# Pool and convolution token mixer followed by a top-4 mixture-of-experts layer

A Trainium2 kernel in raw Bass, and a series of changes to it. Each change is traced through the code, then its result is given.

The kernel normalises and mixes 264 tokens, routes each to four of 32 experts, and handles the experts as items of 64 slots in up to five rounds. For each item the tensor engine multiplies the gathered tokens `XgT` by the gate and up weights into `PS` banks 0 and 1, gathers the next item into bank 5, turns the gate, up and `pick_gate` blocks, and multiplies by the down weights into bank 4. Between these steps it scatters the preceding item's result `yb` through `spread` into banks 6 and 7, three row blocks per item, and the vector engine adds each block to `Y`. The scalar engine copies banks 0, 4 and 5 to SBUF and computes the sigmoid, while the sync engine streams weights into two rings. Counting semaphores, with thresholds computed from the item number i or the pair number, order these accesses.

## The inputs

The reference program's inputs, by name, type and shape:

~~~text
x_prompt: float32 [1, 256, 1024]
x_sample: float32 [8, 1, 1024]
state_pool: float32 [1, 8, 15, 512]
state_conv: float32 [1, 8, 2, 512]
meta_tokens: float32 [16, 1024]
g_mix: float32 [1, 1024]
w_in: float32 [1, 1024, 4096]
w_pool_grp: float32 [1, 4, 128, 128]
pool_scale: float32 [1, 512]
w_pool_up: float32 [1, 512, 1024]
w_conv: float32 [1, 3, 512]
w_conv_out: float32 [1, 512, 1024]
w_o: float32 [1, 1024, 1024]
g_ffn: float32 [1, 1024]
w_router: float32 [1, 1024, 32]
b_router: float32 [1, 32]
w_gu: float32 [1, 32, 1024, 2048]
b_gu: float32 [1, 32, 2048]
w_down: float32 [1, 32, 1024, 1024]
b_down: float32 [1, 32, 1024]
g_final: float32 [1024]
~~~

## The kernel

This version passes the check below. Parts that the changes do not touch are left out, as marked.

~~~python
from contextlib import ExitStack
import concourse.bass as bass
from concourse import mybir
ALU = mybir.AluOpType
ACT = mybir.ActivationFunctionType
AXX = mybir.AxisListType.X
F32 = mybir.dt.float32
I32 = mybir.dt.int32
U32 = mybir.dt.uint32
P = 128
D = 1024
KT = D // P
HALF = 512
CH = HALF // P
META, PROMPT, SAMPLE = 16, 256, 8
TOK = PROMPT + SAMPLE
COLS = META + TOK
NT = 3
WINDOWS = (2, 4, 8, 16)
PBUF, CBUF, CW = 15, 2, 3
E, TOPK = 32, 4
SLOTS = 64
ROUNDS = -(-TOK // SLOTS)
ITEMS = ROUNDS * E
LIMIT, ALPHA, EPS = 7.0, 1.702, 1e-5
NCHUNK = 32
def build(nc, x_prompt, x_sample, state_pool, state_conv, meta_tokens, g_mix, w_in, w_pool_grp, pool_scale,
          w_pool_up, w_conv, w_conv_out, w_o, g_ffn, w_router, b_router, w_gu, b_gu, w_down, b_down, g_final,
          y_prompt, y_sample, new_pool_prompt, new_conv_prompt, new_pool_sample, new_conv_sample):
    with ExitStack() as ctx:
        def sb(name, shape, dt=F32):
            return ctx.enter_context(nc.sbuf_tensor(name, shape, dt))
        def sem(name):
            return ctx.enter_context(nc.semaphore(name))
        gu_ring = sb("gu_ring", [P, 2 * KT, 2 * D])
        down_ring = sb("down_ring", [P, KT, D])
        Y = sb("Y", [P, NT, D])
        XN = sb("XN", [P, NT, D])
# ... lines 39 to 53 left out
        PS = ctx.enter_context(nc.psum_tensor("PS", [P, 8, HALF], F32))
# ... lines 55 to 86 left out
        rt = 4480
        def route(n):
            nonlocal rt
            rt += n
            assert rt <= 6656
            return low[:, rt - n:rt]
# ... lines 93 to 103 left out
        G = route(NT * E).rearrange("p (t e) -> p t e", e=E)
        pos1 = route(NT * E).rearrange("p (t e) -> p t e", e=E)
        GT = route(TOK)
# ... lines 107 to 140 left out
        samp_staged = sem("samp_staged")
        resid = sem("resid")
        x2_turned = sem("x2_turned")
        x2_kept = sem("x2_kept")
        logits_done = sem("logits_done")
        shifted = sem("shifted")
        exped = sem("exped")
        mask_ready = sem("mask_ready")
        ranks = sem("ranks")
        gt_turned = sem("gt_turned")
        gt_kept = sem("gt_kept")
        bd_done = sem("bd_done")
        rounds_ready = sem("rounds_ready")
        stored = sem("stored")
        gu_landed = [sem(f"gu_landed{s}") for s in range(2 * KT)]
        down_landed = [sem(f"down_landed{q}") for q in range(CH)]
        gu_used = sem("gu_used")
        down_used = sem("down_used")
        pick_ready = sem("pick_ready")
        pick_gate_ready = sem("pick_gate_ready")
        gathered = sem("gathered")
        xg_ready = sem("xg_ready")
        spread_turned = sem("spread_turned")
        spread_ready = sem("spread_ready")
        gate_kept = sem("gate_kept")
        up_kept = sem("up_kept")
        gate_turned = sem("gate_turned")
        up_turned = sem("up_turned")
# ... lines 169 to 175 left out
        act_ready = sem("act_ready")
        yb_ready = sem("yb_ready")
        scattered = sem("scattered")
        added = sem("added")
        gfin_landed = sem("gfin_landed")
        fin = sem("fin")
        block = ctx.enter_context(nc.Block())
        def z_evacuated(pe, n):
            if n < 12:
                pe.wait_ge(z_kept, n + 1)
            elif n < 16:
                pe.wait_ge(cv_done, n - 11)
            else:
                pe.wait_ge(z_kept, n - 3)
        @block.sync
        def _(sp):
            for n in range(16):
                if n == 8:
# ... lines 194 to 202 left out
            sp.dma_start(conv_out, w_conv_out[0].rearrange("(k p) n -> p k n", p=P)).then_inc(convout_landed, 16)
            def load_gu(e, parity, k, dynamic):
                src = w_gu[0, bass.ds(e, 1), k * P:(k + 1) * P, :].rearrange("a p n -> (a p) n") if dynamic \
                    else w_gu[0, e, k * P:(k + 1) * P, :]
                sp.dma_start(gu_ring[:, KT * parity + k, :], src).then_inc(gu_landed[KT * parity + k], 16)
            def load_down(e, q, dynamic):
                src = w_down[0, bass.ds(e, 1), 2 * q * P:(2 * q + 2) * P, :].rearrange("a (k p) n -> p (a k) n", p=P) \
                    if dynamic else w_down[0, e, 2 * q * P:(2 * q + 2) * P, :].rearrange("(k p) n -> p k n", p=P)
                sp.dma_start(down_ring[:, 2 * q:2 * q + 2, :], src).then_inc(down_landed[q], 16)
# ... lines 212 to 222 left out
            for k in range(KT):
                load_gu(1, 1, k, False)
            def item_down(i, e):
                for q in range(CH):
                    sp.wait_ge(down_used, 4 * i + (q - 3))
                    load_down(e, q, True)
            def item_gu(i, e, parity):
                for k in range(KT):
                    sp.wait_ge(gu_used, 8 * i + (k - 15))
                    load_gu(e, parity, k, True)
            with sp.Fori(0, E // 2 - 1) as pair:
# ... lines 234 to 244 left out
            with sp.If(rounds > 1):
                with sp.Fori(1, rounds) as r:
                    with sp.Fori(0, E // 2) as pair:
                        for u in range(2):
# ... lines 249 to 251 left out
                            item_down(i, eu)
            sp.wait_ge(gathered, rounds * E + 1)
            sp.dma_start(XN[:, 0, :], g_final.rearrange("(a n) -> a n", a=1).to_broadcast([P, D])
                         ).then_inc(gfin_landed, 16)
# ... lines 256 to 261 left out
        @block.gpsimd
        def _(pool):
            nc.gpsimd.memset(ident[:], 0.0).then_inc(consts, 1)
            nc.gpsimd.memset(below, 1.0).then_inc(consts, 1)
            nc.gpsimd.memset(table[:], -1.0).then_inc(consts, 1)
            nc.gpsimd.iota(scr_a.bitcast(I32)[:, 0:SLOTS], pattern=[[1, SLOTS]], base=0,
                           channel_multiplier=0).then_inc(consts, 1)
            pool.wait_ge(consts, 4)
            nc.gpsimd.affine_select(out=ident[:], in_=ident[:], compare_op=ALU.not_equal, fill=1.0, base=0,
                                    pattern=[[-1, P]], channel_multiplier=1).then_inc(consts, 1)
            nc.gpsimd.affine_select(out=below, in_=below, compare_op=ALU.is_gt, fill=0.0, base=0,
                                    pattern=[[1, P]], channel_multiplier=-1).then_inc(consts, 1)
            nc.gpsimd.tensor_copy(slot_no[:], scr_a.bitcast(I32)[:, 0:SLOTS]).then_inc(consts, 1)
        @block.scalar
        def _(act):
# ... lines 277 to 289 left out
            act.dma_start(new_conv_sample[0, :, 0:CBUF - 1, :], state_conv[0, :, 1:CBUF, :]).then_inc(stored, 16)
            def sum_squares(t, rows, squares):
                nc.scalar.activation(squares, Y[rows, t, :], ACT.Square,
                                     accum_out=stat[rows, 0, t:t + 1]).then_inc(squared, 1)
# ... lines 294 to 300 left out
            for n in range(12):
                dst, cols = ((uT, COLS), (cT, COLS), (bT, TOK))[n // 4]
                act.wait_ge(z_done, n + 1)
                nc.scalar.activation(dst[:, n % 4, :], PS[:, n % 4, 0:cols], ACT.Copy).then_inc(z_kept, 1)
            for n in range(16, 32):
                act.wait_ge(z_done, n + 1)
                nc.scalar.activation(gatesT[:, n - 16, :], PS[:, n % 4, 0:TOK], ACT.Sigmoid).then_inc(z_kept, 1)
                if n == 19:
                    act.wait_ge(tails_turned, 2)
                    nc.scalar.activation(tail_u[0:PBUF + SAMPLE, :], PS[0:PBUF + SAMPLE, 5, :],
                                         ACT.Copy).then_inc(tails_kept, 1)
                    nc.scalar.activation(tail_cv[0:CBUF + SAMPLE, :], PS[0:CBUF + SAMPLE, 6, :],
                                         ACT.Copy).then_inc(tails_kept, 1)
                    act.wait_ge(tails_kept, 2)
                    act.dma_start(new_pool_prompt[0, 0], tail_u[0:PBUF, :]).then_inc(stored, 16)
# ... lines 316 to 327 left out
            for q in range(4):
                nc.scalar.activation(samp_stage[:, 256 * q:256 * q + 256], PS[32 * q:32 * q + SAMPLE, 4, 0:256],
                                     ACT.Copy).then_inc(samp_staged, 1)
            for t in range(NT):
                act.wait_ge(resid, t + 1)
                rows = slice(0, P if t < 2 else SAMPLE)
                sum_squares(t, rows, XN[rows, t, :])
            act.wait_ge(normed, 5)
            nc.scalar.activation(stat[:, 2, :], stat[:, 1, :], ACT.Sqrt).then_inc(rooted, 1)
            act.wait_ge(stored, 16 * 6)
            for t in range(NT):
                act.wait_ge(x2_turned, t + 1)
                if t < 2:
                    for q in range(2):
                        bank = (5 + 2 * t + q) % 8
                        nc.scalar.activation(xn2T[:, 4 * q:4 * q + 4, P * t:P * t + P],
                                             PS[:, bank, :].rearrange("p (k t) -> p k t", k=4),
                                             ACT.Copy).then_inc(x2_kept, 1)
                else:
                    nc.scalar.activation(xn2T[:, :, 2 * P:TOK],
                                         PS[:, 1, 0:KT * SAMPLE].rearrange("p (k t) -> p k t", k=KT),
                                         ACT.Copy).then_inc(x2_kept, 1)
            act.wait_ge(shifted, 1)
            nc.scalar.activation(ex, ex, ACT.Exp).then_inc(exped, 1)
            act.wait_ge(gt_turned, 1)
            nc.scalar.activation(GT[0:E, :], PS[0:E, 4, 0:TOK], ACT.Copy).then_inc(gt_kept, 1)
            def keep_gathered(count):
                act.wait_ge(gathered, count)
                nc.scalar.activation(XgT[:].rearrange("p k s -> p (k s)"), PS[:, 5, :], ACT.Copy).then_inc(xg_ready, 1)
            keep_gathered(1)
            act.wait_ge(rounds_ready, 2)
            rounds = act.value_load(rounds_sb[0:1, 0:1], min_val=1, max_val=ROUNDS)
            with act.Fori(0, rounds * E) as i:
                act.wait_ge(gu_used, 8 * i + 8)
                nc.scalar.activation(hgu[:, 0:HALF], PS[:, 0, :], ACT.Copy).then_inc(gate_kept, 1)
                keep_gathered(i + 2)
                act.wait_ge(spread_turned, i + 1)
                nc.scalar.activation(spread[:].rearrange("p t s -> p (t s)"), PS[:, 4, 0:NT * P],
                                     ACT.Copy).then_inc(spread_ready, 1)
                act.wait_ge(g_ready, i + 1)
                nc.scalar.activation(sig, hgu[:, 0:HALF], ACT.Sigmoid, scale=ALPHA).then_inc(sig_ready, 1)
                act.wait_ge(down_used, 4 * i + 4)
                nc.scalar.activation(yb[:], PS[:, 4, :], ACT.Copy).then_inc(yb_ready, 1)
            for t in range(NT):
                act.wait_ge(added, rounds * (3 * E) + (t + 4))
                rows = slice(0, P if t < 2 else SAMPLE)
                sum_squares(t, rows, XN[rows, t, :] if t else work[:, 0:D])
            act.wait_ge(normed, 9)
            nc.scalar.activation(stat[:, 2, :], stat[:, 1, :], ACT.Sqrt).then_inc(rooted, 1)
        @block.tensor
        def _(pe):
            mm = nc.tensor.matmul
            pe.wait_ge(consts, 7)
            pe.wait_ge(rows_landed, 96)
            nc.tensor.transpose(PS[:, 4, 0:24], param_rows, ident[0:24, 0:24]).then_inc(rows_turned, 1)
            for c in range(16):
                last = nc.tensor.transpose(PS[:, 5, E * c:E * c + E], bgu_rows[:, P * c:P * c + P], ident[0:E, 0:E])
            last.then_inc(rows_turned, 1)
            n = SAMPLE * PBUF
# ... lines 387 to 394 left out
            for t in range(NT):
                pe.wait_ge(normed, 2 + t)
                rows = P if t < 2 else SAMPLE + META
                for k in range(KT):
                    out = PS[:, 2 * t + k // 4, P * (k % 4):P * (k % 4) + P] if t < 2 else PS[:, 4, rows * k:rows * k + rows]
                    last = nc.tensor.transpose(out, XN[0:rows, t, P * k:P * k + P], ident[0:rows, 0:rows])
                last.then_inc(x_turned, 1)
            pe.wait_ge(h_ready, 6)
            for n in range(NCHUNK):
                lo = 0 if n < 8 or 12 <= n < 16 else META
                b = n // 2
                if n % 2 == 0:
# ... lines 407 to 459 left out
            for t in range(NT):
                pe.wait_ge(normed, 6 + t)
                rows = P if t < 2 else SAMPLE
                for k in range(KT):
                    bank = (5 + 2 * t + k // 4) % 8
                    out = PS[:, bank, P * (k % 4):P * (k % 4) + P] if t < 2 else PS[:, 1, rows * k:rows * k + rows]
                    last = nc.tensor.transpose(out, XN[0:rows, t, P * k:P * k + P], ident[0:rows, 0:rows])
                last.then_inc(x2_turned, 1)
            for t in range(NT):
                pe.wait_ge(x2_kept, (2, 4, 5)[t])
                rows = P if t < 2 else SAMPLE
                for k in range(KT):
                    last = mm(PS[0:rows, 2, E * t:E * t + E], xn2T[:, k, P * t:P * t + rows], wr[:, k, :],
# ... lines 473 to 475 left out
            for t in range(NT):
                for s in range(t + 1):
                    mm(PS[:, 3, E * t:E * t + E], below if s == t else ones, mask[:, s, :],
                       start=(s == 0), stop=(s == t))
            for s in range(NT):
# ... lines 481 to 483 left out
            for t in range(NT):
                rows = P if t < 2 else SAMPLE
                last = nc.tensor.transpose(PS[0:E, 4, P * t:P * t + rows], G[0:rows, t, :], ident[0:rows, 0:rows])
            last.then_inc(gt_turned, 1)
            def gather():
                for k in range(KT):
                    for t in range(NT):
                        last = mm(PS[:, 5, SLOTS * k:SLOTS * k + SLOTS], XN[:, t, P * k:P * k + P], pick[:, t, :],
                                  start=(t == 0), stop=(t == NT - 1))
                last.then_inc(gathered, 1)
            def scatter(t):
                for h in range(2):
                    last = mm(PS[:, 6 + h, :], spread[SLOTS * h:SLOTS * h + SLOTS, t, :],
                              yb[SLOTS * h:SLOTS * h + SLOTS, :], start=True, stop=True)
                last.then_inc(scattered, 1)
            pe.wait_ge(pick_ready, 1)
            gather()
            pe.wait_ge(gt_kept, 1)
            for t in range(NT):
                rows = P if t < 2 else SAMPLE
                if t:
                    pe.wait_ge(added, t)
                for h in range(2):
                    last = mm(PS[0:rows, 6 + h, :], GT[0:E, P * t:P * t + rows],
                              bdown_rows[:, HALF * h:HALF * h + HALF], start=True, stop=True)
                last.then_inc(bd_done, 1)
            pe.wait_ge(added, 3)
            pe.wait_ge(rounds_ready, 2)
            rounds = pe.value_load(rounds_sb[0:1, 0:1], min_val=1, max_val=ROUNDS)
            with pe.Fori(0, rounds * (E // 2)) as pair:
                for u in range(2):
                    i = 2 * pair + u
                    pe.wait_ge(xg_ready, i + 1)
                    for k in range(KT):
                        pe.wait_ge(gu_landed[KT * u + k], 16 * pair + 16)
                        w = gu_ring[:, KT * u + k, :]
                        for b in range(2):
                            for h in range(2):
                                last = mm(PS[SLOTS * h:SLOTS * h + SLOTS, b, :], XgT[:, k, :],
                                          w[:, D * b + HALF * h:D * b + HALF * h + HALF],
                                          start=(k == 0), stop=(k == KT - 1))
                        last.then_inc(gu_used, 1)
                        if k in (2, 5):
                            if k == 2:
                                pe.wait_ge(yb_ready, i + 1)
                            pe.wait_ge(added, 3 * i + (k // 3 + 3))
                            scatter(k // 3)
                    pe.wait_ge(pick_ready, i + 2)
                    gather()
                    pe.wait_ge(gate_kept, i + 1)
                    for j in range(CH):
                        last = nc.tensor.transpose(PS[:, 2, P * j:P * j + P], hgu[:, P * j:P * j + P], ident[:])
                    last.then_inc(gate_turned, 1)
                    pe.wait_ge(up_kept, i + 1)
                    for j in range(CH):
                        last = nc.tensor.transpose(PS[:, 3, P * j:P * j + P], hgu[:, HALF + P * j:HALF + P * j + P],
                                                   ident[:])
                    last.then_inc(up_turned, 1)
                    pe.wait_ge(added, 3 * i + 5)
                    scatter(2)
                    pe.wait_ge(pick_gate_ready, i + 1)
                    for t in range(NT):
                        last = nc.tensor.transpose(PS[:, 4, P * t:P * t + P], pick_gate[:, t, :], ident[:])
                    last.then_inc(spread_turned, 1)
                    pe.wait_ge(spread_ready, i + 1)
                    pe.wait_ge(act_ready, i + 1)
                    for f in range(KT):
                        if f % 2 == 0:
                            pe.wait_ge(down_landed[f // 2], 16 * i + 16)
                        for h in range(2):
                            last = mm(PS[SLOTS * h:SLOTS * h + SLOTS, 4, :], actT[:, f % 4, f // 4, :],
                                      down_ring[:, f, HALF * h:HALF * h + HALF], start=(f == 0), stop=(f == KT - 1))
                        if f % 2:
                            last.then_inc(down_used, 1)
            pe.wait_ge(yb_ready, rounds * E + 1)
            for t in range(NT):
                pe.wait_ge(added, rounds * (3 * E) + (t + 3))
                scatter(t)
        @block.vector
        def _(v):
            tt, ts, stt = nc.vector.tensor_tensor, nc.vector.tensor_scalar, nc.vector.scalar_tensor_tensor
            count = [0]
            def step(ins):
                count[0] += 1
                ins.then_inc(dve, 1)
                v.wait_ge(dve, count[0])
            def mark(ins):
                count[0] += 1
                ins.then_inc(dve, 1)
            def done():
                v.wait_ge(dve, count[0])
            mark(nc.vector.memset(stat[:], 1.0))
            mark(nc.vector.memset(XN[:, 2, :], 0.0))
            mark(nc.vector.memset(spread[:], 0.0))
            nc.vector.memset(yb[:], 0.0).then_inc(yb_ready, 1)
            v.wait_ge(rows_turned, 4)
            nc.vector.tensor_copy(params[:], PS[:, 4, 0:24]).then_inc(rows_kept, 1)
            for b in range(2):
                nc.vector.tensor_copy(bias_gu[:, :, b, :, :].rearrange("p e j h -> p h j e"),
                                      PS[:, 5, 256 * b:256 * b + 256].rearrange("p (h j e) -> p h j e", h=2, j=CH)
                                      ).then_inc(rows_kept, 1)
            v.wait_ge(consts, 7)
            nc.vector.tensor_copy(poolT, PS[:, 6, 0:480].rearrange("p (c b r) -> p c b r", c=CH, r=PBUF)
                                  ).then_inc(rows_kept, 1)
            nc.vector.tensor_copy(convT, PS[:, 7, 0:64].rearrange("p (c b r) -> p c b r", c=CH, r=CBUF)
                                  ).then_inc(rows_kept, 1)
            def rstd(n, base):
                v.wait_ge(squared, NT * n + NT)
                done()
                ts(stat[:, 1, :], stat[:, 0, :], 1.0 / D, EPS, ALU.mult, ALU.add).then_inc(normed, 1)
                v.wait_ge(rooted, n + 1)
                step(nc.vector.reciprocal(stat[:, 3, :], stat[:, 2, :]))
            rstd(0, 0)
            for t in range(NT):
                rows = slice(0, P if t < 2 else SAMPLE + META)
                ts(XN[rows, t, :], Y[rows, t, :], stat[rows, 3, t:t + 1], None, ALU.mult).then_inc(normed, 1)
            v.wait_ge(rows_kept, 1)
            for t in range(NT):
                v.wait_ge(x_turned, t + 1)
                if t < 2:
                    for q in range(2):
                        tt(hT[:, 4 * q:4 * q + 4, META + P * t:META + P * t + P],
                           PS[:, 2 * t + q, :].rearrange("p (k t) -> p k t", k=4),
                           params[:, 4 * q:4 * q + 4].unsqueeze(2).to_broadcast([P, 4, P]), ALU.mult).then_inc(h_ready, 1)
                else:
                    src = PS[:, 4, 0:KT * (SAMPLE + META)].rearrange("p (k t) -> p k t", k=KT)
                    tt(hT[:, :, COLS - SAMPLE:COLS], src[:, :, 0:SAMPLE],
# ... lines 611 to 616 left out
            for g, w in enumerate(WINDOWS):
                src, span, bufs = uT[:, g, :], 1, [scr_a, scr_b]
                while span < w:
                    dst = bufs[0]
                    lo = 2 * span - 1
                    step(tt(dst[:, lo:end], src[:, lo:end], src[:, lo - span:end - span], ALU.add))
                    src, span, bufs = dst, 2 * span, bufs[::-1]
                stt(pmT[:, g, 0:PROMPT], src[:, META:end], 1.0 / w, uT[:, g, META:end], ALU.mult,
                    ALU.subtract).then_inc(dve, 1)
                count[0] += 1
                done()
                step(nc.vector.tensor_reduce(scr_a[:, 0:SAMPLE], poolT[:, g, :, PBUF + 1 - w:PBUF], AXX, ALU.add))
                step(tt(scr_a[:, 0:SAMPLE], scr_a[:, 0:SAMPLE], uT[:, g, end:COLS], ALU.add))
                stt(pmT[:, g, PROMPT:TOK], scr_a[:, 0:SAMPLE], 1.0 / w, uT[:, g, end:COLS], ALU.mult,
# ... lines 631 to 653 left out
            for m in range(KT):
                v.wait_ge(branches, m + 1)
                mark(tt(mT[:, m, :], PS[:, 4 + 2 * (m % 2), 0:TOK], gatesT[:, m, :], ALU.mult))
                step(tt(scr_a[:, 0:TOK], PS[:, 5 + 2 * (m % 2), 0:TOK], gatesT[:, KT + m, :], ALU.mult))
                tt(mT[:, m, :], mT[:, m, :], scr_a[:, 0:TOK], ALU.add).then_inc(mixed, 1)
                v.wait_ge(mixed, m + 1)
            for t in range(2):
                v.wait_ge(wo_done, 2 * t + 2)
                tt(Y[:, t, :].rearrange("p (h n) -> p h n", h=2), PS[:, 2 * t:2 * t + 2, :],
                   Y[:, t, :].rearrange("p (h n) -> p h n", h=2), ALU.add).then_inc(resid, 1)
            v.wait_ge(samp_staged, 4)
            tt(Y[0:SAMPLE, 2, :], samp_stage, Y[0:SAMPLE, 2, :], ALU.add).then_inc(resid, 1)
            mark(nc.vector.memset(ones, 1.0))
            mark(nc.vector.memset(logits, 0.0))
# ... lines 668 to 684 left out
            for t in range(NT):
                mark(nc.vector.max(top[:, t, :], logits[:, t, :]))
            done()
            tt(ex, top[:, :, 0:TOPK], top[:, :, 0:1].to_broadcast([P, NT, TOPK]), ALU.subtract).then_inc(shifted, 1)
            for t in range(NT):
                mark(nc.vector.max_index(topi[:, t, :].bitcast(U32), top[:, t, :], logits[:, t, :]))
            done()
            step(nc.vector.tensor_copy(topf, topi.bitcast(U32)))
            for t in range(NT):
                mark(tt(hot[:, t, :, :], slot_no[:, 0:E].unsqueeze(1).to_broadcast([P, TOPK, E]),
                        topf[:, t, 0:TOPK].unsqueeze(2).to_broadcast([P, TOPK, E]), ALU.is_equal))
            done()
            step(nc.vector.tensor_reduce(mask, hot.rearrange("p t k e -> p t e k"), AXX, ALU.add))
            tt(mask, mask, valid.unsqueeze(2).to_broadcast([P, NT, E]), ALU.mult).then_inc(mask_ready, 1)
            v.wait_ge(exped, 1)
            step(nc.vector.tensor_reduce(exs, ex, AXX, ALU.add))
            step(nc.vector.reciprocal(exs, exs))
            step(tt(ex, ex, exs.unsqueeze(2).to_broadcast([P, NT, TOPK]), ALU.mult))
            for t in range(NT):
                mark(tt(hotg[:, t, :, :], hot[:, t, :, :], ex[:, t, :].unsqueeze(2).to_broadcast([P, TOPK, E]),
                        ALU.mult))
            done()
            nc.vector.tensor_reduce(G, hotg.rearrange("p t k e -> p t e k"), AXX, ALU.add).then_inc(mask_ready, 1)
            v.wait_ge(mask_ready, 2)
            v.wait_ge(ranks, 1)
            step(stt(pos1, PS[:, 3, 0:NT * E].rearrange("p (t e) -> p t e", e=E), 1.0, mask, ALU.add, ALU.mult))
            for r in range(ROUNDS):
                mark(ts(table[:, E * r:E * r + E, 0:NT].rearrange("p e t -> p t e"), pos1, -1.0 - SLOTS * r, None,
                        ALU.add))
                mark(nc.vector.tensor_copy(table[:, E * r:E * r + E, NT:2 * NT].rearrange("p e t -> p t e"), G))
            done()
            step(nc.vector.tensor_reduce(most, PS[:, 3, NT * E:NT * E + E], AXX, ALU.max))
            step(tt(over, bounds, most.to_broadcast([P, ROUNDS - 1]), ALU.is_lt))
            step(nc.vector.tensor_reduce(most, over, AXX, ALU.add))
            nc.vector.tensor_scalar(rounds_sb[:], most, 1.0, None, ALU.add).then_inc(rounds_ready, 1)
            def load_item(item, n):
                nc.vector.tensor_copy(cur[:], table[:, item, :] if type(item) is int else
                                      table[:, bass.ds(item, 1), :].rearrange("p a t -> p (a t)")
                                      ).then_inc(cur_ready, 1)
                v.wait_ge(cur_ready, n)
            def make_pick():
                tt(pick[:], slot_no[:].unsqueeze(1).to_broadcast([P, NT, SLOTS]),
                   cur[:, 0:NT].unsqueeze(2).to_broadcast([P, NT, SLOTS]), ALU.is_equal).then_inc(pick_ready, 1)
            load_item(0, 1)
            make_pick()
            for t in range(NT):
                rows = slice(0, P if t < 2 else SAMPLE)
                v.wait_ge(bd_done, t + 1)
                tt(Y[rows, t, :].rearrange("p (h n) -> p h n", h=2), PS[rows, 6:8, :],
                   Y[rows, t, :].rearrange("p (h n) -> p h n", h=2), ALU.add).then_inc(added, 1)
            v.wait_ge(added, 3)
            v.wait_ge(gt_kept, 1)
            v.wait_ge(rounds_ready, 1)
            v.wait_ge(pick_ready, 1)
            rounds = v.value_load(rounds_sb[0:1, 0:1], min_val=1, max_val=ROUNDS)
            nc.vector.memset(spare[:], 0.0).then_inc(rounds_ready, 1)
            def add_rows(t, n):
                rows = slice(0, P if t < 2 else SAMPLE)
                v.wait_ge(scattered, n)
                tt(Y[rows, t, :].rearrange("p (h n) -> p h n", h=2), PS[rows, 6:8, :],
                   Y[rows, t, :].rearrange("p (h n) -> p h n", h=2), ALU.add).then_inc(added, 1)
            with v.Fori(0, rounds) as r:
                with v.Fori(0, E) as e:
                    i = v.snap(r * E + e)
                    v.wait_ge(pick_ready, i + 1)
                    v.wait_ge(gu_used, 8 * i + 1)
                    tt(pick_gate[:, :, 0:SLOTS], pick[:], cur[:, NT:2 * NT].unsqueeze(2).to_broadcast([P, NT, SLOTS]),
                       ALU.mult).then_inc(cur_ready, 1)
                    tt(pick_gate[:, :, SLOTS:2 * SLOTS], pick[:],
                       cur[:, NT:2 * NT].unsqueeze(2).to_broadcast([P, NT, SLOTS]), ALU.mult).then_inc(cur_ready, 1)
                    v.wait_ge(cur_ready, 3 * i + 3)
                    nc.vector.tensor_copy(cur[:], table[:, bass.ds(i + 1, 1), :].rearrange("p a t -> p (a t)")
                                          ).then_inc(cur_ready, 1)
                    nc.vector.memset(spare[:], 0.0).then_inc(pick_gate_ready, 1)
                    v.wait_ge(cur_ready, 3 * i + 4)
                    v.wait_ge(gathered, i + 1)
                    make_pick()
                    add_rows(0, 3 * i + 1)
                    add_rows(1, 3 * i + 2)
                    v.wait_ge(gu_used, 8 * i + 8)
                    nc.vector.tensor_copy(hgu[:, HALF:2 * HALF], PS[:, 1, :]).then_inc(up_kept, 1)
                    def biased(b):
                        tt(hgu[:, HALF * b:HALF * b + HALF].rearrange("p (c s) -> p c s", s=SLOTS),
                           PS[:, 2 + b, :].rearrange("p (c s) -> p c s", s=SLOTS),
                           bias_gu[:, bass.ds(e, 1), b, :, :].rearrange("p a j h -> p (a j h)").unsqueeze(2)
                           .to_broadcast([P, 8, SLOTS]), ALU.add).then_inc((g_biased, u_biased)[b], 1)
                    gate, up = hgu[:, 0:HALF], hgu[:, HALF:2 * HALF]
                    v.wait_ge(gate_turned, i + 1)
                    biased(0)
                    v.wait_ge(g_biased, i + 1)
                    ts(gate, gate, LIMIT, None, ALU.min).then_inc(g_ready, 1)
                    v.wait_ge(up_turned, i + 1)
                    biased(1)
                    v.wait_ge(u_biased, i + 1)
                    ts(up, up, LIMIT, -LIMIT, ALU.min, ALU.max).then_inc(u_ready, 1)
                    v.wait_ge(u_ready, i + 1)
                    v.wait_ge(g_ready, i + 1)
                    stt(up, up, 1.0, gate, ALU.add, ALU.mult).then_inc(gu_product, 1)
                    v.wait_ge(gu_product, i + 1)
                    v.wait_ge(sig_ready, i + 1)
                    tt(actT[:].rearrange("p j h s -> p (j h s)"), up, sig, ALU.mult).then_inc(act_ready, 1)
                    add_rows(2, 3 * i + 3)
            for t in range(NT):
                add_rows(t, rounds * (3 * E) + (t + 1))
            v.wait_ge(squared, 9)
            ts(stat[:, 1, :], stat[:, 0, :], 1.0 / D, EPS, ALU.mult, ALU.add).then_inc(normed, 1)
            v.wait_ge(rooted, 3)
            step(nc.vector.reciprocal(stat[:, 3, :], stat[:, 2, :]))
            v.wait_ge(gfin_landed, 16)
            for t in range(NT):
                rows = slice(0, P if t < 2 else SAMPLE)
                stt(Y[rows, t, :], Y[rows, t, :], stat[rows, 3, t:t + 1], XN[rows, 0, :], ALU.mult,
                    ALU.mult).then_inc(fin, 1)
_INS = ['x_prompt', 'x_sample', 'state_pool', 'state_conv', 'meta_tokens', 'g_mix', 'w_in', 'w_pool_grp', 'pool_scale',
        'w_pool_up', 'w_conv', 'w_conv_out', 'w_o', 'g_ffn', 'w_router', 'b_router', 'w_gu', 'b_gu', 'w_down', 'b_down',
        'g_final']
_OUTS = [((1, PROMPT, D), 'float32'), ((SAMPLE, 1, D), 'float32'), ((1, 1, PBUF, HALF), 'float32'),
         ((1, 1, CBUF, HALF), 'float32'), ((1, SAMPLE, PBUF, HALF), 'float32'), ((1, SAMPLE, CBUF, HALF), 'float32')]
def kernel(**inputs):
# ... lines 804 to 809 left out
    for name in _INS:
        a = _np.ascontiguousarray(inputs[name])
        arrays[f"in_{name}_dram"] = a
        args.append(nc.dram_tensor(f"in_{name}_dram", a.shape, _mybir.dt.from_np(a.dtype), kind="ExternalInput").ap())
    for i, (shape, dtype) in enumerate(_OUTS):
        dt = _mybir.dt.from_np(_np.dtype(dtype))
        args.append(nc.dram_tensor(f"out_{i}_dram", shape, dt, kind="ExternalOutput").ap())
# ... lines 817 to 820 left out
~~~

## The check

Each version is built for the chip and then run in the instruction-level simulator with its race detector on. The run must end, and the outputs must be finite and agree with the reference within bounds. A version can fail by a data race (a PSUM bank conflict among them), a semaphore race, a deadlock, NaN or inf, wrong values, a read of memory that it has not written, or a refusal by the build. The simulator fills memory that was never written with NaN and refuses most reads of bytes that still belong to an earlier tile.

## Change 1, to the kernel above

~~~diff
--- before.py
+++ after.py
@@ -747,7 +747,7 @@
                 with v.Fori(0, E) as e:
                     i = v.snap(r * E + e)
                     v.wait_ge(pick_ready, i + 1)
-                    v.wait_ge(gu_used, 8 * i + 1)
+                    v.wait_ge(spread_turned, i)
                     tt(pick_gate[:, :, 0:SLOTS], pick[:], cur[:, NT:2 * NT].unsqueeze(2).to_broadcast([P, NT, SLOTS]),
                        ALU.mult).then_inc(cur_ready, 1)
                     tt(pick_gate[:, :, SLOTS:2 * SLOTS], pick[:],
~~~

The change makes the vector engine wait for `spread_turned` at `i`, in place of `gu_used` at `8 * i + 1`, before it writes `pick_gate`. Two things are to be checked: whether the tensor engine's transposes of `pick_gate` for the preceding item are complete before `pick_gate` is overwritten, and whether every other access that the `gu_used` wait ordered is still ordered by some remaining wait.

The transposes `nc.tensor.transpose(PS[:, 4, P * t:P * t + P], pick_gate[:, t, :], ident[:])` read the buffer, and the last of the three raises `spread_turned`, once per item. The Trainium skill, page TensorE: Matmul & The Clock Gate, states that matmuls complete in program order, and that a transpose is a matmul. A count of i therefore means that item i - 1 has finished with `pick_gate`; item 0 asks for 0 and overwrites nothing in use. Those transposes need `pick_gate_ready` at i, raised in item i - 1, so the wait can be met.

Before `v.wait_ge(gu_used, 8 * i + 8)` the vector engine also writes `cur`, `spare`, `pick` and `Y`. `cur` and `spare` are ordered by `pick_ready` at i + 1 and `cur_ready` at 3i + 3. `pick` is read by `gather()`; the first call and i loop calls make i + 1, the `gathered` count awaited before `make_pick()`. `add_rows` reads banks 6 and 7 after `scattered` at 3i + 1 and 3i + 2. The writes of `hgu` and `actT` follow the wait for 8i + 8, which includes 8i + 1.

Verdict: it passes the check.

Result: the version passed the check.

## Change 2, on top of change 1

~~~diff
--- before.py
+++ after.py
@@ -150,6 +150,7 @@
         gt_turned = sem("gt_turned")
         gt_kept = sem("gt_kept")
         bd_done = sem("bd_done")
+        bd_added = sem("bd_added")
         rounds_ready = sem("rounds_ready")
         stored = sem("stored")
         gu_landed = [sem(f"gu_landed{s}") for s in range(2 * KT)]
@@ -369,9 +370,9 @@
                 act.wait_ge(down_used, 4 * i + 4)
                 nc.scalar.activation(yb[:], PS[:, 4, :], ACT.Copy).then_inc(yb_ready, 1)
             for t in range(NT):
-                act.wait_ge(added, rounds * (3 * E) + (t + 4))
+                act.wait_ge(added, rounds * (3 * E) + (t + 1))
                 rows = slice(0, P if t < 2 else SAMPLE)
-                sum_squares(t, rows, XN[rows, t, :] if t else work[:, 0:D])
+                sum_squares(t, rows, work[rows, 0:D])
             act.wait_ge(normed, 9)
             nc.scalar.activation(stat[:, 2, :], stat[:, 1, :], ACT.Sqrt).then_inc(rooted, 1)
         @block.tensor
@@ -502,18 +503,20 @@
             for t in range(NT):
                 rows = P if t < 2 else SAMPLE
                 if t:
-                    pe.wait_ge(added, t)
+                    pe.wait_ge(bd_added, t)
                 for h in range(2):
                     last = mm(PS[0:rows, 6 + h, :], GT[0:E, P * t:P * t + rows],
                               bdown_rows[:, HALF * h:HALF * h + HALF], start=True, stop=True)
                 last.then_inc(bd_done, 1)
-            pe.wait_ge(added, 3)
+            pe.wait_ge(bd_added, 3)
             pe.wait_ge(rounds_ready, 2)
             rounds = pe.value_load(rounds_sb[0:1, 0:1], min_val=1, max_val=ROUNDS)
             with pe.Fori(0, rounds * (E // 2)) as pair:
                 for u in range(2):
                     i = 2 * pair + u
                     pe.wait_ge(xg_ready, i + 1)
+                    pe.wait_ge(gate_kept, i)
+                    pe.wait_ge(up_kept, i)
                     for k in range(KT):
                         pe.wait_ge(gu_landed[KT * u + k], 16 * pair + 16)
                         w = gu_ring[:, KT * u + k, :]
@@ -525,8 +528,8 @@
                         last.then_inc(gu_used, 1)
                         if k in (2, 5):
                             if k == 2:
-                                pe.wait_ge(yb_ready, i + 1)
-                            pe.wait_ge(added, 3 * i + (k // 3 + 3))
+                                pe.wait_ge(yb_ready, i)
+                            pe.wait_ge(added, 3 * i + k // 3)
                             scatter(k // 3)
                     pe.wait_ge(pick_ready, i + 2)
                     gather()
@@ -539,7 +542,7 @@
                         last = nc.tensor.transpose(PS[:, 3, P * j:P * j + P], hgu[:, HALF + P * j:HALF + P * j + P],
                                                    ident[:])
                     last.then_inc(up_turned, 1)
-                    pe.wait_ge(added, 3 * i + 5)
+                    pe.wait_ge(added, 3 * i + 2)
                     scatter(2)
                     pe.wait_ge(pick_gate_ready, i + 1)
                     for t in range(NT):
@@ -555,9 +558,9 @@
                                       down_ring[:, f, HALF * h:HALF * h + HALF], start=(f == 0), stop=(f == KT - 1))
                         if f % 2:
                             last.then_inc(down_used, 1)
-            pe.wait_ge(yb_ready, rounds * E + 1)
-            for t in range(NT):
-                pe.wait_ge(added, rounds * (3 * E) + (t + 3))
+            pe.wait_ge(yb_ready, rounds * E)
+            for t in range(NT):
+                pe.wait_ge(added, rounds * (3 * E) + t)
                 scatter(t)
         @block.vector
         def _(v):
@@ -575,7 +578,7 @@
             mark(nc.vector.memset(stat[:], 1.0))
             mark(nc.vector.memset(XN[:, 2, :], 0.0))
             mark(nc.vector.memset(spread[:], 0.0))
-            nc.vector.memset(yb[:], 0.0).then_inc(yb_ready, 1)
+            mark(nc.vector.memset(yb[:], 0.0))
             v.wait_ge(rows_turned, 4)
             nc.vector.tensor_copy(params[:], PS[:, 4, 0:24]).then_inc(rows_kept, 1)
             for b in range(2):
@@ -731,8 +734,8 @@
                 rows = slice(0, P if t < 2 else SAMPLE)
                 v.wait_ge(bd_done, t + 1)
                 tt(Y[rows, t, :].rearrange("p (h n) -> p h n", h=2), PS[rows, 6:8, :],
-                   Y[rows, t, :].rearrange("p (h n) -> p h n", h=2), ALU.add).then_inc(added, 1)
-            v.wait_ge(added, 3)
+                   Y[rows, t, :].rearrange("p (h n) -> p h n", h=2), ALU.add).then_inc(bd_added, 1)
+            v.wait_ge(bd_added, 3)
             v.wait_ge(gt_kept, 1)
             v.wait_ge(rounds_ready, 1)
             v.wait_ge(pick_ready, 1)
@@ -759,8 +762,8 @@
                     v.wait_ge(cur_ready, 3 * i + 4)
                     v.wait_ge(gathered, i + 1)
                     make_pick()
-                    add_rows(0, 3 * i + 1)
-                    add_rows(1, 3 * i + 2)
+                    for t in range(NT):
+                        add_rows(t, 3 * i + (t + 1))
                     v.wait_ge(gu_used, 8 * i + 8)
                     nc.vector.tensor_copy(hgu[:, HALF:2 * HALF], PS[:, 1, :]).then_inc(up_kept, 1)
                     def biased(b):
@@ -783,7 +786,6 @@
                     v.wait_ge(gu_product, i + 1)
                     v.wait_ge(sig_ready, i + 1)
                     tt(actT[:].rearrange("p j h s -> p (j h s)"), up, sig, ALU.mult).then_inc(act_ready, 1)
-                    add_rows(2, 3 * i + 3)
             for t in range(NT):
                 add_rows(t, rounds * (3 * E) + (t + 1))
             v.wait_ge(squared, 9)
~~~

The change counts bias additions on `bd_added`, renumbers `added` and `yb_ready`, sends all final squares to `work`, and moves `add_rows(2)` ahead of the `up_kept` copy. Two things are to be checked: whether the tensor engine can reach each item's `scatter(2)` without needing an `up_kept` increment that follows `add_rows(2)`, and whether the three `sum_squares` writes may share `work`.

In item 0, `scatter(0)` and `scatter(1)` stand inside the k loop and bring `scattered` to 2; their waits ask `added` for 0 and 1, and `add_rows` for t = 0 supplies the 1. `gather()` and the gate transposes follow, then `pe.wait_ge(up_kept, i + 1)` asks for 1. `scatter(2)`, the third increment of `scattered`, stands behind that wait.

On the vector engine `add_rows(t, 3 * i + (t + 1))` with t = 2 waits for `scattered` at 3. The copy of `PS[:, 1, :]` into `hgu`, which raises `up_kept`, comes after that call. So `scattered` stays at 2 until `up_kept` is 1, and `up_kept` stays at 0 until `scattered` is 3: neither engine can move.

The three `sum_squares` calls put their sums in separate columns `stat[rows, 0, t:t + 1]`, which the closing `ts` reads, but their squares all go to the same columns of `work`, and no wait for `squared` stands between them. Those calls stand after the scalar engine's loop, where item 0 waits for `spread_turned` at 1. That increment lies behind the blocked `scatter(2)`, so item 0 never ends.

Verdict: it deadlocks.

Result: the version deadlocked.

~~~text
DeadlockException: Deadlock detected!
simulate(): machine quiescent with 17 timeline(s) still parked — deadlock:
  Core 0: PE waits for DVE, DVE waits for PE.
  The program has branches, so an instruction said to be still to come may never run.
  Core 0: PE is stuck at I-1496 (Matmult, kernel.py:542): up_kept (Sem180) is 0 and must be >= 1. DVE I-2043 (TensorCopy, kernel.py:768) would add 1, but comes 2 instructions after I-2037, where DVE is stuck.
  Core 0: DVE is stuck at 
~~~

## Change 3, to the kernel above

~~~diff
--- before.py
+++ after.py
@@ -351,16 +351,20 @@
             nc.scalar.activation(ex, ex, ACT.Exp).then_inc(exped, 1)
             act.wait_ge(gt_turned, 1)
             nc.scalar.activation(GT[0:E, :], PS[0:E, 4, 0:TOK], ACT.Copy).then_inc(gt_kept, 1)
-            def keep_gathered(count):
+            def keep_gathered(half, count):
                 act.wait_ge(gathered, count)
-                nc.scalar.activation(XgT[:].rearrange("p k s -> p (k s)"), PS[:, 5, :], ACT.Copy).then_inc(xg_ready, 1)
-            keep_gathered(1)
+                nc.scalar.activation(XgT[:, 4 * half:4 * half + 4, :],
+                                     PS[:, 5, 256 * half:256 * half + 256].rearrange("p (k s) -> p k s", k=4),
+                                     ACT.Copy).then_inc(xg_ready, 1)
+            keep_gathered(0, 1)
+            keep_gathered(1, 2)
             act.wait_ge(rounds_ready, 2)
             rounds = act.value_load(rounds_sb[0:1, 0:1], min_val=1, max_val=ROUNDS)
             with act.Fori(0, rounds * E) as i:
                 act.wait_ge(gu_used, 8 * i + 8)
                 nc.scalar.activation(hgu[:, 0:HALF], PS[:, 0, :], ACT.Copy).then_inc(gate_kept, 1)
-                keep_gathered(i + 2)
+                keep_gathered(0, 2 * i + 3)
+                keep_gathered(1, 2 * i + 4)
                 act.wait_ge(spread_turned, i + 1)
                 nc.scalar.activation(spread[:].rearrange("p t s -> p (t s)"), PS[:, 4, 0:NT * P],
                                      ACT.Copy).then_inc(spread_ready, 1)
~~~

The change splits the copy of `PS` bank 5 into `XgT` into two halves, each with its own `gathered` threshold and `xg_ready` increment. Two things are to be checked: whether `gather()` raises `gathered` often enough to meet each threshold in `keep_gathered`, and whether the tensor engine's wait on `xg_ready` at `i + 1` covers both halves of `XgT` for the item.

`gather()` ends in one `last.then_inc(gathered, 1)`. It is called once before the loop and once per item, so one round of 32 items ends at 33, while `keep_gathered(1, 2 * i + 4)` asks for 66 in its last item. Already the second call, `keep_gathered(1, 2)`, needs the `gather()` that the tensor engine issues in item 0 after all eight k steps.

`xg_ready` now rises once per half. `keep_gathered(0, 1)` fills `XgT[:, 0:4, :]` and raises it to 1, which satisfies `pe.wait_ge(xg_ready, i + 1)` for item 0. Steps k = 0 to 3 read filled columns. Between the scatter at k = 2 and the matmuls of k = 4 the only waits are on `gu_landed`, so `mm` reads `XgT[:, 4, :]` while the copy that fills columns 4 to 7 is still waiting for `gathered` at 2.

A second fault lies later: in item 0 the scalar engine waits for `gathered` at 3 before it raises `spread_ready`, and the tensor engine needs `spread_ready` before item 1's `gather()`. The unwritten columns are read first, at k = 4.

Verdict: it reads memory that it has not written, or goes out of bounds.

Result: the version read memory that it had not written, or went out of bounds.

~~~text
RuntimeError: Attempt to read data for sbuf tensor XgT (id: 17) accessed memory that's uninitialized
~~~

## Change 4, to the kernel above

~~~diff
--- before.py
+++ after.py
@@ -539,7 +539,7 @@
                         last = nc.tensor.transpose(PS[:, 3, P * j:P * j + P], hgu[:, HALF + P * j:HALF + P * j + P],
                                                    ident[:])
                     last.then_inc(up_turned, 1)
-                    pe.wait_ge(added, 3 * i + 5)
+                    pe.wait_ge(added, 3 * i + 2)
                     scatter(2)
                     pe.wait_ge(pick_gate_ready, i + 1)
                     for t in range(NT):
~~~

The change lowers the threshold on `added` that the tensor engine awaits before `scatter(2)` from `3 * i + 5` to `3 * i + 2`. Two things are to be checked: whether the vector engine's read of `PS` banks 6 and 7 in `add_rows(1)` is complete before `scatter(2)` writes them, and whether the `up_kept` wait at `i + 1` orders that read before `scatter(2)`.

The bias additions raise `added` to 3, and each `add_rows` call adds one, so `add_rows(1)` of item i is increment 3i + 5. At k = 5 the tensor engine has already waited for 3i + 4. The new threshold of 3i + 2 is therefore met on arrival and orders nothing; the read of banks 6 and 7 has to be covered by an earlier wait on the tensor engine.

`up_kept` rises once per item, on `nc.vector.tensor_copy(hgu[:, HALF:2 * HALF], PS[:, 1, :])`. In the vector engine's program that copy follows `add_rows(1, 3 * i + 2)`. The Trainium skill, page PSUM — Partial Sum Buffer, states that the VectorE queue is strict FIFO, and its page VectorE: DVE Perf Modes shows one eight-stage pipeline in which an op's last input is consumed before its drain. An op that is not held may start before the pipe is empty, but it enters that pipe behind the addition. A finished copy thus means that `add_rows(1)` has finished reading both banks.

The tensor engine executes `pe.wait_ge(up_kept, i + 1)` and four transposes into bank 3 before `scatter(2)`. The next writer, `scatter(0)` of item i + 1, still waits for `added` at 3i + 6, which is `add_rows(2)`.

Verdict: it passes the check.

Result: the version passed the check.

## Change 5, on top of change 1

~~~diff
--- before.py
+++ after.py
@@ -150,6 +150,7 @@
         gt_turned = sem("gt_turned")
         gt_kept = sem("gt_kept")
         bd_done = sem("bd_done")
+        bd_added = sem("bd_added")
         rounds_ready = sem("rounds_ready")
         stored = sem("stored")
         gu_landed = [sem(f"gu_landed{s}") for s in range(2 * KT)]
@@ -369,7 +370,7 @@
                 act.wait_ge(down_used, 4 * i + 4)
                 nc.scalar.activation(yb[:], PS[:, 4, :], ACT.Copy).then_inc(yb_ready, 1)
             for t in range(NT):
-                act.wait_ge(added, rounds * (3 * E) + (t + 4))
+                act.wait_ge(added, rounds * (3 * E) + (t + 1))
                 rows = slice(0, P if t < 2 else SAMPLE)
                 sum_squares(t, rows, XN[rows, t, :] if t else work[:, 0:D])
             act.wait_ge(normed, 9)
@@ -502,18 +503,20 @@
             for t in range(NT):
                 rows = P if t < 2 else SAMPLE
                 if t:
-                    pe.wait_ge(added, t)
+                    pe.wait_ge(bd_added, t)
                 for h in range(2):
                     last = mm(PS[0:rows, 6 + h, :], GT[0:E, P * t:P * t + rows],
                               bdown_rows[:, HALF * h:HALF * h + HALF], start=True, stop=True)
                 last.then_inc(bd_done, 1)
-            pe.wait_ge(added, 3)
+            pe.wait_ge(bd_added, 3)
             pe.wait_ge(rounds_ready, 2)
             rounds = pe.value_load(rounds_sb[0:1, 0:1], min_val=1, max_val=ROUNDS)
             with pe.Fori(0, rounds * (E // 2)) as pair:
                 for u in range(2):
                     i = 2 * pair + u
                     pe.wait_ge(xg_ready, i + 1)
+                    pe.wait_ge(gate_kept, i)
+                    pe.wait_ge(up_kept, i)
                     for k in range(KT):
                         pe.wait_ge(gu_landed[KT * u + k], 16 * pair + 16)
                         w = gu_ring[:, KT * u + k, :]
@@ -525,8 +528,8 @@
                         last.then_inc(gu_used, 1)
                         if k in (2, 5):
                             if k == 2:
-                                pe.wait_ge(yb_ready, i + 1)
-                            pe.wait_ge(added, 3 * i + (k // 3 + 3))
+                                pe.wait_ge(yb_ready, i)
+                            pe.wait_ge(added, 3 * i + k // 3)
                             scatter(k // 3)
                     pe.wait_ge(pick_ready, i + 2)
                     gather()
@@ -539,7 +542,7 @@
                         last = nc.tensor.transpose(PS[:, 3, P * j:P * j + P], hgu[:, HALF + P * j:HALF + P * j + P],
                                                    ident[:])
                     last.then_inc(up_turned, 1)
-                    pe.wait_ge(added, 3 * i + 5)
+                    pe.wait_ge(added, 3 * i + 2)
                     scatter(2)
                     pe.wait_ge(pick_gate_ready, i + 1)
                     for t in range(NT):
@@ -555,9 +558,9 @@
                                       down_ring[:, f, HALF * h:HALF * h + HALF], start=(f == 0), stop=(f == KT - 1))
                         if f % 2:
                             last.then_inc(down_used, 1)
-            pe.wait_ge(yb_ready, rounds * E + 1)
-            for t in range(NT):
-                pe.wait_ge(added, rounds * (3 * E) + (t + 3))
+            pe.wait_ge(yb_ready, rounds * E)
+            for t in range(NT):
+                pe.wait_ge(added, rounds * (3 * E) + t)
                 scatter(t)
         @block.vector
         def _(v):
@@ -575,7 +578,7 @@
             mark(nc.vector.memset(stat[:], 1.0))
             mark(nc.vector.memset(XN[:, 2, :], 0.0))
             mark(nc.vector.memset(spread[:], 0.0))
-            nc.vector.memset(yb[:], 0.0).then_inc(yb_ready, 1)
+            mark(nc.vector.memset(yb[:], 0.0))
             v.wait_ge(rows_turned, 4)
             nc.vector.tensor_copy(params[:], PS[:, 4, 0:24]).then_inc(rows_kept, 1)
             for b in range(2):
@@ -731,8 +734,8 @@
                 rows = slice(0, P if t < 2 else SAMPLE)
                 v.wait_ge(bd_done, t + 1)
                 tt(Y[rows, t, :].rearrange("p (h n) -> p h n", h=2), PS[rows, 6:8, :],
-                   Y[rows, t, :].rearrange("p (h n) -> p h n", h=2), ALU.add).then_inc(added, 1)
-            v.wait_ge(added, 3)
+                   Y[rows, t, :].rearrange("p (h n) -> p h n", h=2), ALU.add).then_inc(bd_added, 1)
+            v.wait_ge(bd_added, 3)
             v.wait_ge(gt_kept, 1)
             v.wait_ge(rounds_ready, 1)
             v.wait_ge(pick_ready, 1)
~~~

The change counts bias additions on `bd_added`, lowers the `added` thresholds by three and those of `yb_ready` by one, and adds waits on `gate_kept` and `up_kept`. Two things are to be checked: whether every wait on `added` still names the same `add_rows` call as before, and whether the memset of `yb` is ordered before the first item's `scatter` without its `yb_ready` increment.

The bias additions used to be the first three increments of `added`; they now raise `bd_added`, so `add_rows(t)` of item i is increment 3i + t + 1. `3 * i + k // 3` gives 3i at k = 2, which is `add_rows(2)` of item i - 1, and 3i + 1 at k = 5, which is `add_rows(0)` of item i; 3i + 2 before `scatter(2)` is `add_rows(1)`. After the loop the tensor engine asks for rounds * 96 + t and the scalar engine for one more, each the same addition as in the version it starts from. Item 0's threshold of 0 is safe because `pe.wait_ge(bd_added, 3)` has ordered the bias reads of banks 6 and 7. The waits for `gate_kept` and `up_kept` at i repeat those of item i - 1.

`yb_ready` at i names the copy into `yb` of item i - 1. The memset is the fourth `mark`, so `done()` in `rstd(0, 0)` waits for `dve` at 4 before `normed` is raised. The tensor engine waits for `normed` at 2 before its first transpose of `XN`, which precedes every scatter.

Verdict: it passes the check.

Result: the version passed the check.
